# A change to a kernel

A Trainium2 kernel in Tile. Each change is traced through the code before it is run; then its result is given, and at the end why.

## The inputs

From the reference program:

~~~python
D_MODEL = 1024
BATCH = 1
SEQ = 1024
DEPTH = 1
DEC_BATCH = 1
DEC_SEQ = 64
PAST_LEN = 512
CHUNK = 64
LEFT_CHUNKS = 8
BAND = 512
N_HEADS_SB = 8
N_HEADS_CB = 8
HEAD_DIM = 64
WIDTH_SB = 512
WIDTH_CB = 512
REL_CLIP = 128
Q_BLOCK = 128
EPS = 1e-6
NEG_INF = -1e30
ATTN_SCALE = 0.125
IN_COLS = 6144
SPLIT_POINTS = (512, 1024, 1536, 2048, 2560, 3072, 3584, 4096, 5120)
kernel_name = "hybrid_stickbreak_chunkband_stream_step"
_drawn_inputs = setup_inputs
def setup_inputs(seed: int = 0) -> dict:
    key = jax.random.key(seed)
    ks = jax.random.split(key, 14)
    f = jnp.float32
    r = min(BAND, PAST_LEN)
    def nrm(k, shape, scale):
        return jax.random.normal(k, shape, f) * scale
    return {
        "x_prompt": nrm(ks[0], (BATCH, SEQ, D_MODEL), 1.0),
        "x_sample": nrm(ks[1], (DEC_BATCH, DEC_SEQ, D_MODEL), 1.0),
        "cache_sb_k": nrm(ks[2], (DEPTH, DEC_BATCH, PAST_LEN, N_HEADS_SB, HEAD_DIM), 1.0),
        "cache_sb_v": nrm(ks[3], (DEPTH, DEC_BATCH, PAST_LEN, N_HEADS_SB, HEAD_DIM), 1.0),
        "cache_cb_k": nrm(ks[4], (DEPTH, DEC_BATCH, r, N_HEADS_CB, HEAD_DIM), 1.0),
        "cache_cb_v": nrm(ks[5], (DEPTH, DEC_BATCH, r, N_HEADS_CB, HEAD_DIM), 1.0),
        "norm_w": 1.0 + nrm(ks[6], (DEPTH, D_MODEL), 0.05),
        "w_in": nrm(ks[7], (DEPTH, D_MODEL, IN_COLS), D_MODEL ** -0.5),
        "q_norm_w": 1.0 + nrm(ks[8], (DEPTH, HEAD_DIM), 0.05),
        "k_norm_w": 1.0 + nrm(ks[9], (DEPTH, HEAD_DIM), 0.05),
        "rel_bias": nrm(ks[10], (DEPTH, N_HEADS_CB, 2 * REL_CLIP + 1), 0.5),
        "w_proj_sb": nrm(ks[11], (DEPTH, WIDTH_SB, D_MODEL), WIDTH_SB ** -0.5),
        "w_proj_cb": nrm(ks[12], (DEPTH, WIDTH_CB, D_MODEL), WIDTH_CB ** -0.5),
        "w_out": nrm(ks[13], (DEPTH, D_MODEL, D_MODEL), D_MODEL ** -0.5),
    }
def setup_inputs(seed=0):
    import zlib
    import numpy as np
    out = dict(_drawn_inputs(seed))
    spreads = {}
    factors = {'cache_sb_k': 4.589, 'cache_cb_k': 3.275, 'q_norm_w': 8.0, 'rel_bias': 4.11}
    for name, (base, spread) in spreads.items():
        noise = np.random.default_rng([zlib.crc32(name.encode()), seed]).standard_normal(out[name].shape)
        drawn = base * np.exp(spread * noise) if base else spread * noise
        out[name] = jnp.asarray(drawn.astype(out[name].dtype))
    for name, factor in factors.items():
        out[name] = (out[name] * factor).astype(out[name].dtype)
    return out
~~~

## The kernel

This version passes the check below. Parts that the changes do not touch are left out, as marked.

~~~python
from contextlib import ExitStack
import concourse.bass as bass
import concourse.tile as tile
from concourse import mybir
from concourse._compat import with_exitstack
from concourse.masks import make_identity
F32 = mybir.dt.float32
F32R = mybir.dt.float32r
AF = mybir.ActivationFunctionType
OP = mybir.AluOpType
AX = mybir.AxisListType
PS = bass.MemoryType.PSUM
DR = bass.MemoryType.DRAM
D = 1024
KT = 8
NP = 1024
NS = 64
T = NP + NS
NT = 9
PAST = 512
NPAIR = 4
EPS = 1e-6
BIG = 1e30
CH = [(0, 384), (384, 768), (768, 1088)]
HF = T // 2
XC = [(0, 256), (256, HF)]
@with_exitstack
def hybrid_step_kernel(ctx: ExitStack, tc: tile.TileContext, x_prompt, x_sample, c_sbk, c_sbv, c_cbk, c_cbv,
                       norm_w, w_in, q_norm_w, k_norm_w, rel_bias, w_proj_sb, w_proj_cb, w_out,
                       y_p, y_s, o_sbk_p, o_sbv_p, o_cbk_p, o_cbv_p, o_sbk_s, o_sbv_s, o_cbk_s, o_cbv_s):
    nc = tc.nc
    V, A, G, TE, SP = nc.vector, nc.scalar, nc.gpsimd, nc.tensor, nc.sync
# ... lines 33 to 37 left out
    o_sbk_p, o_sbv_p, o_cbk_p, o_cbv_p, o_sbk_s, o_sbv_s, o_cbk_s, o_cbv_s = (
        a[0, 0].rearrange("t h d -> t (h d)")
        for a in (o_sbk_p, o_sbv_p, o_cbk_p, o_cbv_p, o_sbk_s, o_sbv_s, o_cbk_s, o_cbv_s))
    y_p, y_s = y_p[0], y_s[0]
    def rdma(out, in_):
        out, in_ = (a if isinstance(a, bass.AP) else a[:] for a in (out, in_))
        SP.dma_start(out.bitcast(F32), in_.bitcast(F32))
    def rows(t):
        return 128 if t < 8 else NS
    def tok(prompt, sample, t):
        return prompt[t * 128:(t + 1) * 128] if t < 8 else sample[:, :]
    def xc(t):
        return t * 128 if t < 4 else HF + (t - 4) * 128
    def pieces(a, b):
        out = []
        for c0, c1, n0 in ((0, 512, 0), (512, HF, NP), (HF, HF + 512, 512), (HF + 512, T, NP + 32)):
            x, y = max(a, c0), min(b, c1)
            if x < y:
                out.append((x - a, n0 + x - c0, y - x))
        return out
    dram = ctx.enter_context(tc.tile_pool(name="dram", bufs=1, space=DR))
    d_sbv = dram.tile([T, 512], F32, name="d_sbv")
    d_dv = dram.tile([T + PAST, 512], F32, name="d_dv")
    d_cbv = dram.tile([T, 512], F32, name="d_cbv")
    d_qT = {b: [dram.tile([128, 2, T], F32R, name=f"d_q{b}T{p}") for p in range(NPAIR)] for b in ("sb", "cb")}
    d_kT = {b: [dram.tile([128, 2, T], F32R, name=f"d_k{b}T{p}") for p in range(NPAIR)] for b in ("sb", "cb")}
    d_cT = {b: [dram.tile([128, 2, PAST], F32R, name=f"d_c{b}T{p}") for p in range(NPAIR)] for b in ("sb", "cb")}
    d_z = {b: [dram.tile([128, T], F32, name=f"d_z{b}{p}") for p in range(NPAIR)] for b in ("sb", "cb")}
    d_g = {b: [dram.tile([128, T], F32, name=f"d_g{b}{u}") for u in range(KT)] for b in ("sb", "cb")}
    d_o = {b: [[dram.tile([128, w], F32, name=f"d_o{b}{p}{h}") for h, w in enumerate((768, T - 768))]
               for p in range(NPAIR)] for b in ("sb", "cb")}
    d_rb = [dram.tile([128, 768], F32, name=f"d_rb{h}") for h in range(8)]
    consts = ctx.enter_context(tc.tile_pool(name="consts", bufs=1))
    def pad(pool, n):
        pool.tile([128, n // 4], F32, name=f"pad{n}", bufs=1)
    pad(consts, 96)
    ident = consts.tile([128, 128], F32, name="ident")
    make_identity(nc, ident)
    pad(consts, 64)
    wpool = ctx.enter_context(tc.tile_pool(name="wp", bufs=2))
    class Weights:
        def __init__(self):
            self.src, self.raw, self.sp = {}, {}, {}
        def load(self, key, pool, src, shape, extra="", nx=1):
            raw = pool.tile(shape, F32, name="wraw" + extra, bufs=nx if extra else 2)
            SP.dma_start(raw, src)
            self.raw[key] = (raw, pool, shape, extra)
        def hi(self, key):
            raw, pool, shape, extra = self.raw[key]
            h = pool.tile(shape, F32R, name="whi" + extra, bufs=2)
            A.activation(h, raw, AF.Copy)
            self.sp[key] = (h, None)
        def lo(self, key, eng=None):
            raw, pool, shape, extra = self.raw.pop(key)
            h = self.sp[key][0]
            l = pool.tile(shape, F32R, name="wlo" + extra, bufs=2)
            (eng or G).tensor_tensor(out=l, in0=raw, in1=h[:].bitcast(F32), op=OP.subtract)
            self.sp[key] = (h, l)
        def split(self, key, eng=None):
            self.hi(key)
            self.lo(key, eng)
    W = Weights()
    def load_unit(j):
        c = units[j][1]
        W.load(("u", j), wpool, w_in[:, c:c + 128].rearrange("(k p) n -> p k n", p=128), [128, KT, 128])
    xpool = ctx.enter_context(tc.tile_pool(name="xn", bufs=1, side="right"))
    x0 = xpool.tile([128, 4, T], F32R, name="xa")
    xm = xpool.tile([128, 2, 4, T], F32R, name="xm")
    x3 = xpool.tile([128, 4, T], F32R, name="xb")
    xhl = [[x0[:], xm[:, 0]], [xm[:, 1], x3[:]]]
    def xk(s, k):
        return xhl[s][k // 4][:, k % 4]
# ... lines 110 to 115 left out
    pairs += [("copy", 5120 + 128 * j, d_g["cb"][j:j + 2]) for j in range(0, 4, 2)]
    units = [("ev_act", 5120 + 128 * j, (AF.Copy, d_g["cb"][j])) for j in range(4, KT)]
    def put_t(dst, src):
        A.activation(dst[0], src, AF.Copy)
        V.tensor_tensor(out=dst[1], in0=src, in1=dst[0].bitcast(F32), op=OP.subtract)
    def make_t(tm, pool):
        x = lambda s, h, k, c: xhl[s][h][:, k, c * HF:(c + 1) * HF].bitcast(F32)
        def put(n, k, src):
            put_t([tm[n][s][:, k] for s in range(2)], src)
        def sub(a, b, k):
            d = pool.tile([128, HF], F32, name="d")
            V.tensor_tensor(out=d, in0=x(0, *a[:1], k, a[1]), in1=x(0, *b[:1], k, b[1]), op=OP.subtract)
            V.tensor_tensor(out=d, in0=d, in1=x(1, *a[:1], k, a[1]), op=OP.add)
            V.tensor_tensor(out=d, in0=d, in1=x(1, *b[:1], k, b[1]), op=OP.subtract)
            return d
        def less(h, c, d, k):
            e = pool.tile([128, HF], F32, name="d")
            V.tensor_tensor(out=e, in0=x(0, h, k, c), in1=d, op=OP.subtract)
            V.tensor_tensor(out=e, in0=e, in1=x(1, h, k, c), op=OP.add)
            return e
        def sums_of(k):
            d = sub((0, 1), (0, 0), k)
            yield 0, k, d
            d = less(1, 1, d, k)
            yield 1, k, d
            yield 3, k, less(1, 0, d, k)
            yield 2, k, sub((1, 1), (0, 1), k)
# ... lines 143 to 150 left out
    psF = ctx.enter_context(tc.tile_pool(name="af", bufs=2, space=PS))
    with ExitStack() as ph:
        sx = ExitStack()
        natx = sx.enter_context(tc.tile_pool(name="natx", bufs=2))
        pn = ph.enter_context(tc.tile_pool(name="pn", bufs=2, side="right"))
        p1x = ExitStack()
        p1 = p1x.enter_context(tc.tile_pool(name="p1", bufs=2))
        psA = ph.enter_context(tc.tile_pool(name="p1acc", bufs=1, space=PS))
        psT = ph.enter_context(tc.tile_pool(name="p1tr", bufs=2, space=PS))
        psK = ph.enter_context(tc.tile_pool(name="p1k", bufs=1, space=PS))
        TO = [8] + list(range(8))
        NB = [1024, 2560, 2816, 2048, 2304, 1280, 3072, 3328]
        nb = len(NB)
        xts, xns, hl, cks = {}, {}, {}, {}
        def load_x(t):
            xt = p1.tile([128, D], F32, name="xt", bufs=4)
            SP.dma_start(xt[:rows(t)], tok(x_prompt, x_sample, t))
            xts[t] = xt
        def load_nat(i, h):
            W.load((i, h), wpool if h == 0 else natx,
                   w_in[h * 512:(h + 1) * 512, NB[i]:NB[i] + 256].rearrange("(k p) n -> p k n", p=128),
                   [128, 4, 256], "" if h == 0 else "x")
        load_x(8)
        nw8 = pn.tile([8, 128], F32, name="nw8", bufs=1)
# ... lines 175 to 180 left out
        half = pn.tile([128, 8], F32, name="half", bufs=1)
        G.memset(half, -0.5)
        wqk = pn.tile([128, 2, 64], F32, name="wqk", bufs=1)
        rbs = {}
        def load_rb():
            rbs[0] = p1.tile([128, 8, 257], F32, name="ck", bufs=1)
            SP.dma_start(rbs[0], rel_bias[0:1].to_broadcast([128, 8, 257]))
        def make_rb(h):
            rb = rbs[0]
            rx = p1.tile([128, 768], F32, name="rx", bufs=3)
            V.tensor_scalar(rx[:, 0:512], rb[:, h, 256:257].to_broadcast([128, 512]), -1.0, None, op0=OP.mult)
            V.tensor_scalar(rx[:, 512:768], rb[:, h, 255::-1], -1.0, None, op0=OP.mult)
            SP.dma_start(d_rb[h], rx)
        def rsqrt(dst, src, scale, n):
            G.tensor_scalar(dst, src, scale, EPS, op0=OP.mult, op1=OP.add)
            G.tensor_tensor(out=dst, in0=dst, in1=half[:src.shape[0], :n], op=OP.pow)
        rst = {}
        def prep_s(t):
            r = rows(t)
            sq = p1.tile([128, D], F32, name="sq", bufs=1)
            ms = p1.tile([128, 1], F32, name="ms", bufs=4)
            rst[t] = p1.tile([128, 1], F32, name="rs", bufs=4)
            A.activation(sq[:r], xts[t][:r], AF.Square, accum_out=ms[:r])
            rsqrt(rst[t][:r], ms[:r], 1.0 / D, 1)
        def prep_a(t):
            r = rows(t)
            xt = xts.pop(t)
            xn = p1.tile([128, D], F32, name="xn", bufs=2)
            for c in (slice(0, 512), slice(512, D)):
                V.scalar_tensor_tensor(xn[:r, c], xt[:r, c], rst[t][:r], nw[:r, c], op0=OP.mult, op1=OP.mult)
            xns[t] = xn
        xs = pn.tile([128, KT, 128], F32R, name="xs", bufs=1)
        def prep_b(t):
            r = rows(t)
            xn = xns.pop(t)
            for hf in range(2):
                pt = psT.tile([128, 4, 128], F32, name="pt")
                for k in range(4):
                    TE.transpose(pt[:, k, :r], xn[:r, (hf * 4 + k) * 128:(hf * 4 + k + 1) * 128], ident[:r, :r])
                if t == 8:
                    s = xs[:, hf * 4:hf * 4 + 4]
                    A.activation(s[:, :, 0:64], pt[:, :, :r], AF.Copy)
                    V.tensor_tensor(out=s[:, :, 64:128], in0=pt[:, :, :r], in1=s[:, :, 0:64].bitcast(F32),
                                    op=OP.subtract)
                    continue
                h, l = (xhl[s][hf][:, :, xc(t):xc(t) + r] for s in range(2))
                A.activation(h, pt[:, :, :r], AF.Copy)
                V.tensor_tensor(out=l, in0=pt[:, :, :r], in1=h.bitcast(F32), op=OP.subtract)
        def fold(pool, ps):
            n = ps.shape[-1]
            lo = pool.tile([64, 256], F32, name="fl", bufs=1)
            A.activation(lo[:, :n], ps[64:128], AF.Copy)
            V.tensor_tensor(out=lo[:, :n], in0=ps[0:64], in1=lo[:, :n], op=OP.add)
            return lo
        def evac_nat(i, t, ps):
            r = rows(t)
            if t == 8:
                ps = fold(pn, ps)
            c0 = NB[i]
            grp = c0 // 512
            n0 = c0 % 512
            if grp in (2, 6):
                v = pn.tile([128, 256], F32, name="vst", bufs=3)
                A.activation(v[:r], ps[:r, :], AF.Copy)
# ... lines 245 to 253 left out
            sq = p1.tile([128, 256], F32, name="sqn")
            ms = p1.tile([128, 4], F32, name="msn")
            rs = p1.tile([128, 4], F32, name="rsn", bufs=3)
            qn = p1.tile([128, 4, 64], F32, name="qn", bufs=5)
            A.activation(qn[:r].rearrange("p h d -> p (h d)"), ps[:r, :], AF.Copy)
            A.activation(sq[:r], ps[:r, :], AF.Square)
            V.tensor_reduce(ms[:r], sq[:r].rearrange("p (h d) -> p h d", d=64), axis=AX.X, op=OP.add)
            rsqrt(rs[:r], ms[:r], 1.0 / 64, 4)
            return qn, rs
        def norm_nat(i, t, qn, rs):
            r = rows(t)
            n0 = NB[i] % 512
            isk = 1 if NB[i] // 512 == 5 else 0
            V.tensor_tensor(out=qn[:r], in0=qn[:r], in1=rs[:r, :, None].to_broadcast([r, 4, 64]), op=OP.mult)
            V.tensor_tensor(out=qn[:r], in0=qn[:r], in1=wqk[:r, None, isk, :].to_broadcast([r, 4, 64]),
                            op=OP.mult)
            if isk:
                if t == 8:
# ... lines 272 to 275 left out
        def post_nat(i, t, qn):
# ... lines 277 to 280 left out
            if t in (8, 4):
                hl[0] = p1.tile([128, 2, 2, 576], F32R, name="hl", bufs=3)
            h = hl[0]
            pt = psK.tile([128, 2, 128], F32, name="pk")
# ... lines 285 to 287 left out
            c = 512 if t == 8 else (t % 4) * 128
            o = slice(c, c + r)
            A.activation(h[:, :, 0, o], pt[:, :, :r], AF.Copy)
            V.tensor_tensor(out=h[:, :, 1, o], in0=pt[:, :, :r], in1=h[:, :, 0, o].bitcast(F32), op=OP.subtract)
            dst = (d_kT if isk else d_qT)["cb"]
# ... lines 293 to 297 left out
        def cache_load(b):
            src = c_sbk if b == "sb" else c_cbk
            ck = p1.tile([128, 4, 512], F32, name="ck", bufs=1)
            SP.dma_start(ck, src.rearrange("(t p) c -> p t c", p=128))
            cks[b] = ck
        def cache_pair(b, p):
            pt = psK.tile([128, 4, 128], F32, name="pc")
            for t in range(4):
                TE.transpose(pt[:, t], cks[b][:, t, p * 128:(p + 1) * 128], ident)
            h = p1.tile([128, 2, 512], F32R, name="hc", bufs=1)
            A.activation(h[:, 0], pt[:].rearrange("p t c -> p (t c)"), AF.Copy)
            V.tensor_tensor(out=h[:, 1], in0=pt[:].rearrange("p t c -> p (t c)"), in1=h[:, 0].bitcast(F32),
                            op=OP.subtract)
            rdma(d_cT[b][p], h)
        raws, blk, sums = {}, {}, {}
        def load_raw(n):
            if n >= 2 * len(pairs):
                if n == 2 * len(pairs):
                    load_unit(0)
                return
            i, h = divmod(n, 2)
            c = pairs[i][1]
            own = n % 3 == 2
            raws[n] = (natx if own else wpool).tile([128, 4, 256], F32, name="wrawx" if own else "wraw",
                                                    bufs=1 if own else 2)
            SP.dma_start(raws[n], w_in[h * 512:(h + 1) * 512, c:c + 256].rearrange("(k p) n -> p k n", p=128))
        def presum(n):
# ... lines 325 to 329 left out
            def total(x, y, op):
                d = ws.tile([128, 4, 128], F32, name="ws")
                V.tensor_tensor(out=d, in0=x, in1=y, op=op)
                return d[:]
            if s == 1:
                sums[1] = total(r1[:, :, b], r2[:, :, b], OP.add)
                sums[2] = total(sums[1], r1[:, :, a], OP.subtract)
            elif s == 4:
# ... lines 338 to 341 left out
        def prep(n):
            i, s = divmod(n, 7)
            if i >= len(pairs):
                return
            a, b = slice(0, 128), slice(128, 256)
            r1, r2 = raws[2 * i], raws[2 * i + 1] if s else None
            if s == 0:
# ... lines 349 to 353 left out
            else:
                src = sums[{1: 2, 2: 1, 4: 3, 6: 4}[s]]
            shape = [128, 2, 4, 128]
            if s in (2, 3, 4):
                t = natx.tile(shape, F32R, name="wlox" if s == 3 else "whix", bufs=2)
            else:
                t = wpool.tile(shape, F32R, name="whi" if s in (0, 5) else "wlo", bufs=2)
            A.activation(t[:, 0], src, AF.Copy)
            G.tensor_tensor(out=t[:, 1], in0=src, in1=t[:, 0].bitcast(F32), op=OP.subtract)
            blk[n] = t
# ... lines 364 to 366 left out
        idle = psK.tile([128, 4, 128], F32, name="pc")
        def beat(n):
            for k in range(n):
                TE.matmul(idle[:, k % 4], ident, ident, start=True, stop=True)
        beat(4)
        nwt = pn.tile([128, 8], F32, name="nwt", bufs=1)
        spread = [psF.tile([128, 512], F32, name="acc") for c in range(2)]
# ... lines 374 to 376 left out
        nw = p1.tile([128, D], F32, name="nw", bufs=1)
        for c in range(2):
            for k in range(4):
                TE.transpose(spread[c][:, k * 128:(k + 1) * 128],
                             nwt[:, 4 * c + k:4 * c + k + 1].to_broadcast([128, 128]), ident)
            V.tensor_copy(nw[:, c * 512:(c + 1) * 512], spread[c])
        beat(5)
        prep_s(8)
        prep_a(8)
        prep_s(0)
        prep_b(8)
        beat(3)
        prep_a(0)
        W.hi((0, 0))
        W.hi((0, 1))
        W.lo((0, 0), V)
        W.lo((0, 1), V)
        load_x(4)
        pend, raw1 = [], None
        def ready(j):
            if 2 < j < 7:
                prep_a(j + 1)
            prep_b(j)
            if j == 0:
                prep_s(1)
            if j < 3:
                prep_a(j + 1)
            if j + 2 < 8:
                prep_s(j + 2)
            if j + 5 < 8:
                load_x(j + 5)
        def product(ps, t, ns, k, n, first, last):
            w = W.sp[i, k // 4][n // (ns - 1)][:, k % 4]
            x = xs[:, k] if t == 8 else xk(n % 2, k)[:, xc(t):xc(t) + rows(t)]
            TE.matmul(ps, x, w, start=first, stop=last)
        for i in range(nb):
            for ti, t in enumerate(TO):
                r = rows(t)
                last = (i, ti) >= (nb - 1, NT - 3)
                ps = (psA if ti % 3 == 2 and not last else psF).tile([128, 512], F32, name="acc")[:, :256]
                ns = 2 if t == 8 else 3
                steps = [(k, n) for k in range(KT) for n in range(ns)]
                if i == 0:
                    steps.sort(key=lambda e: (e[1], e[0]))
                    if ti == 0:
                        part8, steps = steps[12:], steps[:12]
# ... lines 423 to 429 left out
                if i == 0 and ti == 0:
                    ps8 = ps
                    continue
                if i == 0 and ti == 1:
                    evac_nat(0, 8, ps8)
                if len(pend) >= 3 or (pend and pend[0][0] < i and ti > 3):
                    post_nat(*pend.pop(0))
                got = evac_nat(i, t, ps)
                if raw1:
# ... lines 439 to 459 left out
                if i >= 5 and p1x is not None and not pend and not raw1 and ti >= 3:
                    p1x.close()
                    p1x = None
                    tp = sx.enter_context(tc.tile_pool(name="tp", bufs=1))
                    pad(tp, 64)
                    tms = [[tp.tile([128, 4, HF], F32R, name=f"t{n}{s}") for s in "hl"] for n in range(4)]
                    ws = sx.enter_context(tc.tile_pool(name="ws", bufs=3))
                    tq = ph.enter_context(tc.tile_pool(name="tq", bufs=3))
# ... lines 468 to 497 left out
    with ExitStack() as ph:
        up = ph.enter_context(tc.tile_pool(name="a2u", bufs=3, side="right"))
        psB = ph.enter_context(tc.tile_pool(name="a2p", bufs=1, space=PS))
        LEAD, HB = 5, 4
        later = []
        def soon(n, f):
            later.append([n, f])
        def step():
            for e in later[:]:
                e[0] -= 1
                if e[0] < 0:
                    later.remove(e)
                    e[1]()
        def stores(pair, half, c, src, dst):
            a, b = XC[c]
            for o, n0, n in pieces(half * HF + a, half * HF + b):
                pair(dst[..., n0:n0 + n], src[..., o:o + n])
        def emit(i, w, half, c, src, ps):
# ... lines 516 to 518 left out
            if kind in ("sig", "silu", "copy"):
                sg = up.tile([128, 2, 288], F32R, name="hl", bufs=HB)[:, 0].bitcast(F32)
# ... lines 521 to 525 left out
            h = up.tile([128, 2, 288], F32R, name="hl", bufs=HB)
# ... lines 527 to 534 left out
            if ps:
                kf = up.tile([128, 288], F32, name="kf", bufs=2)
                V.tensor_copy(kf[:, :n], src[:, :n])
            def out():
                pt = psF.tile([128, 512], F32, name="acc")
                ko = up.tile([128, 2, 128], F32, name="ko", bufs=4)
# ... lines 541 to 543 left out
                if c == 1:
                    TE.transpose(pt[:32, 256:384], kf[:, 256:288], ident)
                    kos = up.tile([32, 128], F32, name="kos", bufs=2)
# ... lines 547 to 553 left out
        def dv_load(r0, rows_, cur, prev, c):
            a, b = (up.tile([128, 256], F32, name=x, bufs=3) for x in ("dva", "dvb"))
            if len(prev) == 1 and prev[0] is None:
                G.memset(a[0:1], 0.0)
                SP.dma_start(a[1:rows_], cur[0:rows_ - 1, c])
            else:
                o = 0
                for q in prev:
                    SP.dma_start(a[o:o + q.shape[0]], q[:, c])
                    o += q.shape[0]
            SP.dma_start(b[:rows_], cur[:, c])
            dvs.append((r0, rows_, c, a, b))
        def dv_sub():
            r0, r, c, a, b = dvs.pop(0)
            G.tensor_tensor(out=a[:r], in0=a[:r], in1=b[:r], op=OP.subtract)
            soon(0, lambda: SP.dma_start(d_dv[r0:r0 + r, c], a[:r]))
# ... lines 570 to 576 left out
        def dv_step(load):
            if load and dv_jobs:
                dv_load(*dv_jobs.pop(0))
            elif not load and (len(dvs) > 1 or dvs and not dv_jobs):
                dv_sub()
# ... lines 582 to 589 left out
        BANK = "1231223"
        for i in range(len(pairs)):
            bank, s1, u2, u3 = {}, {}, {}, {}
            for s in range(7):
# ... lines 594 to 604 left out
                for c, (a, b) in enumerate(XC):
                    m = b - a
                    if s < 3:
                        bank[BANK[s], c] = psB.tile([128, 512], F32, name=f"b{BANK[s]}{c}")
# ... lines 609 to 613 left out
                    if s == 0:
                        s1[c] = up.tile([128, 288], F32, name="s1")
                        A.activation(s1[c][:, :m], ps[:, :m], AF.Copy)
                    elif s in (1, 4):
                        u = up.tile([128, 288], F32, name="u2" if s == 1 else "u3")
# ... lines 619 to 637 left out
    ak = att.enter_context(tc.tile_pool(name="ak", bufs=2))
    pad(ak, 64)
    am = att.enter_context(tc.tile_pool(name="am", bufs=2))
    pad(am, 64)
    psZ = att.enter_context(tc.tile_pool(name="az", bufs=3, space=PS))
    psT = att.enter_context(tc.tile_pool(name="at", bufs=2, space=PS))
    psO = att.enter_context(tc.tile_pool(name="ao", bufs=1, space=PS))
    ab = att.enter_context(tc.tile_pool(name="ab", bufs=1))
    sbx = ExitStack()
    ax = sbx.enter_context(tc.tile_pool(name="axs", bufs=2))
    imp = ax.tile([128, NP], F32, name="imp", bufs=1)
    G.memset(imp[:, 0:896], 0.0)
    V.tensor_tensor_scan(imp[:, 896:1024], ident, ident, 0.0, op0=OP.max, op1=OP.max)
    ims = ax.tile([128, 576], F32, name="ims", bufs=1)
# ... lines 652 to 654 left out
    vl = ax.tile([128, NPAIR, 16], F32, name="vl", bufs=1)
    vrow = ax.tile([16, 512], F32, name="vrow", bufs=1)
    def load_vl():
        SP.dma_start(vrow[0:8], d_sbv[0:NP].rearrange("(t q) c -> t q c", q=128)[:, 127])
        SP.dma_start(vrow[8:9], d_sbv[T - 1:T])
    def make_vl():
        pt = psT.tile([128, 4, 128], F32, name="pt")
        for p in range(NPAIR):
            TE.transpose(pt[:, p, 0:9], vrow[0:9, p * 128:(p + 1) * 128], ident[0:9, 0:9])
        V.tensor_copy(vl[:, :, 0:9], pt[:, :, 0:9])
    deferred = []
    def flush(every=False):
        todo = deferred[:]
        deferred.clear()
        for n, f in todo:
            if n <= 0 or every:
                f()
            else:
                deferred.append((n - 1, f))
    def store_later(dst, src, n=0):
        deferred.append((0, lambda: G.dma_start(dst, src)))
    def place_k(dst, src, o0, o1, a, b):
        for hd in range(2):
            for m in range(2):
                rdma(dst[m * 64:m * 64 + 64, hd, a:b], src[hd * 64:hd * 64 + 64, m, o0:o1])
    def place_q(dst, src, o0, o1):
        for hd in range(2):
            h = slice(64 * hd, 64 * hd + 64)
            if o0 == NP:
                rdma(dst[h, :, h], src[h, :, o0:o1])
                continue
            for dup in range(2):
                rdma(dst[dup * 64:dup * 64 + 64, 2 * hd:2 * hd + 2, 0:o1 - o0], src[h, :, o0:o1])
    SQ, KS, VP, BI, st, wT, zts = {}, {}, {}, {}, {}, {}, {}
    sqs = am.tile([128, 2, 128], F32R, name="sqs", bufs=1)
    G.memset(sqs[:].bitcast(F32), 0.0)
    def alloc_q(key, ci):
        if ci == 3:
            SQ[key, 3] = sqs
        else:
            n = min(CH[ci][1], NP) - CH[ci][0]
            SQ[key, ci] = am.tile([128, 4, n], F32R, name=f"sq{ci}", bufs=2 if ci == 2 else 1)
        return SQ[key, ci]
    def alloc_k(key, s):
        if s:
            KS[key, 1] = ak.tile([128, 2, 576], F32R, name="kss", bufs=1)
        else:
            KS[key, 0] = ak.tile([128, 2, NP], F32R, name="ks", bufs=2)
        return KS[key, s]
    def load_v(b, p):
        src, cache, n0 = (d_dv, d_dv[NP:NP + PAST], NP + PAST) if b == "sb" else (d_cbv, c_cbv, NP)
        c = slice(p * 128, (p + 1) * 128)
        vp = am.tile([128, 8, 128], F32, name="vp", bufs=2)
        vs = am.tile([128, 5, 128], F32, name="vs", bufs=1)
        SP.dma_start(vp, src[0:NP, c].rearrange("(t q) c -> q t c", q=128))
        SP.dma_start(vs[:, 0:4], cache[:, c].rearrange("(t q) c -> q t c", q=128))
        SP.dma_start(vs[0:64, 4], src[n0:n0 + NS, c])
        VP[b, p] = (vp, vs)
    def load_q(b, p, ci):
        x, y = CH[ci] if ci < 3 else (NP, T)
        if ci < 3:
            y = min(y, NP)
        place_q(alloc_q((b, p), ci), d_qT[b][p][:], x, y)
    def load_k(b, p, s):
        if s:
            ks = alloc_k((b, p), 1)
            rdma(ks[:, :, 0:512], d_cT[b][p])
            rdma(ks[:, :, 512:576], d_kT[b][p][:, :, NP:T])
        else:
            place_k(alloc_k((b, p), 0), d_kT[b][p][:], 0, NP, 0, NP)
    def ev_act(func, dst, ci, a, b, ps):
        n = b - a
        sg = am.tile([128, 384], F32, name="sg", bufs=3)
        A.activation(sg[:, :n], ps[:, :n], func)
        for o, n0, m in pieces(a, b):
            store_later(dst[:, n0:n0 + m], sg[:, o:o + m])
    KIND = {"ev_act": ev_act}
# ... lines 732 to 747 left out
    def run_fill():
        for j, (kind, c, args) in enumerate(units):
            wh, wl = W.sp.pop(("u", j))
            for ci, (a, b) in enumerate(CH):
                ps = psF.tile([128, 512], F32, name="acc")
                for k in range(KT):
                    for n, (w, x) in enumerate(((wh, 0), (wh, 1), (wl, 0))):
                        TE.matmul(ps[:, :b - a], w[:, k], xk(x, k)[:, a:b], start=k == 0 and n == 0,
                                  stop=k == KT - 1 and n == 2)
                        if ci == k == n == 0 and j + 1 == len(units):
                            load_og("sb", 0, late["y"])
                            late["tbx"] = ExitStack()
                            late["tbp"] = late["tbx"].enter_context(tc.tile_pool(name="tbp", bufs=1, side="right"))
# ... lines 761 to 776 left out
        late["tbt"] = xpool.tile([128, KT, T], F32, name="xm")
# ... lines 778 to 781 left out
    def og(b, s, p):
        return xhl[s][s][:, p] if b == "sb" else late["og"][s][:, p]
    def tb(u):
        return late["tbt"][:, u]
    def load_proj(i):
        if i < 8:
            w = w_proj_sb if i < 4 else w_proj_cb
            c = (i % 4) * 256
            if i < 4:
                W.load(("p", i), wpool, w[:, c:c + 256].rearrange("(k p) n -> p k n", p=128), [128, 4, 256])
                return
            raw = wpool.tile([128, 4, 256], F32, name="wraw")
            for g in range(2):
                n = 512 * g + 128 * (i - 4)
                SP.dma_start(raw[:, :, 128 * g:128 * g + 128], w[:, n:n + 128].rearrange("(k p) n -> p k n", p=128))
            W.raw["p", i] = (raw, wpool, [128, 4, 256], "")
    ots = {}
    def load_og(b, ci, stage, ps=range(NPAIR)):
        a, e = CH[ci]
        for p in ps:
            if b == "sb":
                ots[ci, p] = stage.tile([128, 384], F32, name="ot", bufs=4)
            elif p % 2 == 0:
                t = stage.tile([128, 2, 384], F32, name="ot", bufs=2)
                ots[ci, p], ots[ci, p + 1] = t[:, 0], t[:, 1]
            SP.dma_start(ots[ci, p][:, :e - a], d_o[b][p][ci // 2][:, a - 768 * (ci // 2):e - 768 * (ci // 2)])
            when[b, ci, p] = tick[0]
    def og_hi(b, ci, p):
        a, e = CH[ci]
        A.activation(og(b, 0, p)[:, a:e], ots[ci, p][:, :e - a], AF.Copy)
    def og_lo(b, ci, p):
        a, e = CH[ci]
        ot = ots.pop((ci, p))
        (V if p % 2 and (b, ci) not in (("cb", 0), ("cb", 1)) else G).tensor_tensor(out=og(b, 1, p)[:, a:e], in0=ot[:, :e - a],
                                          in1=og(b, 0, p)[:, a:e].bitcast(F32), op=OP.subtract)
    def make_og(b, ci):
        for p in range(NPAIR):
            og_hi(b, ci, p)
            og_lo(b, ci, p)
    gts = {}
    def load_gate(pool, name, key, us, ci):
        a, e = CH[ci]
        gts[key] = pool.tile([128, 2, 384], F32, name=name, bufs=2)
        for w, d in enumerate(us):
            SP.dma_start(gts[key][:, w, :e - a], d[:, a:e])
    def proj_sb(pool):
# ... lines 828 to 831 left out
        for j, (i, ci) in enumerate(order):
# ... lines 833 to 839 left out
            for uu in range(2):
                cw = slice(uu * 128, uu * 128 + 128)
                ps = psF.tile([128, 512], F32, name="acc")
# ... lines 843 to 855 left out
    def load_gcb(j):
        if j < 12:
            i, ci = divmod(j, 3)
            load_gate(*((late["tbp"], "gt") if j % 4 < 2 else (late["y"], "ot")), ("cb", j),
                      (d_g["cb"][i], d_g["cb"][i + 4]), ci)
    def sig(j):
        if j < 12:
            a, e = CH[j % 3]
            t = gts["cb", j][:, :, :e - a]
            A.activation(t, t, AF.Sigmoid)
    def proj_cb(j):
# ... lines 867 to 878 left out
        if ci:
            ps = late["psB"].tile([128, 2, 512], F32, name=f"b{ci + 1}")
            pp = [ps[:, uu] for uu in range(2)]
        else:
            pp = [late["psA"].tile([128, 512], F32, name=f"b1{uu}") for uu in range(2)]
# ... lines 884 to 895 left out
    def kept(u, a, e):
        hh, hl = late["h"][u // 4]
        return hh[:, u % 4, a:e], hl[:, u % 4, a:e], tb(u)[:, a:e]
    def keep_hi(j):
        i, ci = divmod(j, 3)
        a, e = CH[ci]
        for u, z in ((i, 512), (i + 4, NP)):
            if a < min(e, z):
                hh, _, f = kept(u, a, min(e, z))
                A.activation(hh, f, AF.Copy)
    def keep_lo(j):
        i, ci = divmod(j, 3)
        a, e = CH[ci]
        for u, z in ((i, 512), (i + 4, NP)):
            if a < min(e, z):
                hh, hl, f = kept(u, a, min(e, z))
                G.tensor_tensor(out=hl, in0=f, in1=hh.bitcast(F32), op=OP.subtract)
    def sums_h(k):
        f, tk = late["tbt"], late["tk"][k]
        x = lambda h, c: f[:, k + 4 * h, 512 * c:512 * c + 512]
        d = [psF.tile([128, 512], F32, name="acc")[:] for _ in range(2)]
        def high(n):
            for j in range(2):
                A.activation(tk[:, 0, n + j], d[j], AF.Copy)
        def low(n):
            for j in range(2):
                V.tensor_tensor(out=tk[:, 1, n + j], in0=d[j], in1=tk[:, 0, n + j].bitcast(F32), op=OP.subtract)
# ... lines 923 to 927 left out
        V.tensor_tensor(out=d[1], in0=x(1, 1), in1=d[0], op=OP.subtract)
        V.tensor_tensor(out=d[0], in0=x(1, 0), in1=d[1], op=OP.subtract)
# ... lines 930 to 936 left out
    def fill(n):
        back = min(owed[0], 3)
        n += back
        owed[0] -= back
        while n > 0:
            if prog[0] == len(units) - 2 and "sb" not in late:
                owed[0] += n
                return
            v = next(gen, None)
            if not v:
                return
            n -= 1
    seq = [(b, p, t, hd) for b in ("sb", "cb") for p in range(NPAIR) for t in [8] + list(range(8))
           for hd in range(2) if t < 8 or hd == 0]
    def band(b, t):
        if t == 8:
            return 0, 576
        if b == "sb":
            return 0, (t + 1) * 128
        k0 = max(0, t - 4)
        return k0, (t + 1 - k0) * 128
    def qk(i):
        b, p, t, hd = seq[i]
        key = (b, p)
# ... lines 961 to 963 left out
        be = am.tile([128, NP], F32, name="be", bufs=5)
# ... lines 965 to 968 left out
        if b == "cb":
            kp = am.tile([128, 4], F32, name="sm", bufs=6)
            bt = BI[2 * p + hd] if t < 8 else BI["s", p]
            off = 0 if t == 8 else 640 - n
        for j, (x, y) in enumerate(hs):
            z = psZ.tile([128, 512], F32, name="z")
# ... lines 975 to 986 left out
    def soft(i):
        n = band(*seq[i][::2])[1]
        be, kp = st[i]
        j = 1 if n > 512 else 0
        A.activation(be[:, :n], be[:, :n], AF.Exp, bias=kp[:, j:j + 1], scale=-1.0, accum_out=kp[:, 2:3])
    def mid(i):
        b, p, t, hd = seq[i]
        r = 128
        k0, n = band(b, t)
        be, kp = st[i]
        if b == "sb":
            im = ims[:] if t == 8 else imp[:, NP - n:NP]
            V.tensor_tensor_scan(be[:r, n - 1::-1], be[:r, n - 1::-1], im[:, ::-1], 0.0, op0=OP.mult, op1=OP.max)
        else:
            V.reciprocal(kp[:r, 3:4], kp[:r, 2:3])
            A.activation(be[:r, :n], be[:r, :n], AF.Copy, scale=kp[:r, 3:4])
    def wbase(b, j):
        return max(0, 2 * j - 4) if b == "cb" and j < 4 else 0
    flip = [0]
    def tr(i):
# ... lines 1007 to 1017 left out
        for g, kbs in groups.items():
            wk = (b, p, j, hd, g)
            if wk not in wT:
                wT[wk] = ak.tile([128, 4, 256], F32, name="wT", bufs=6)
            w = wT[wk]
            pt = psT.tile([128, 4, 128], F32, name="pt")
# ... lines 1024 to 1038 left out
    def load_z(b, p, j):
        zt = ak.tile([128, 256], F32, name="zt", bufs=4)
        nq = 256 if j < 4 else 64
        SP.dma_start(zt[:, :nq], d_z[b][p][:, 256 * j:256 * j + nq])
        zts[b, p, j] = zt
    def av(b, p, j):
        o = psO.tile([128, 256], F32, name="o")
# ... lines 1046 to 1097 left out
    def load_bias(h):
        bt = ab.tile([128, 640], F32, name="bias", bufs=4)
        src = d_rb[h][0:1, 127:128]
        SP.dma_start(bt, bass.AP(tensor=src.tensor, offset=src.offset, ap=[[767, 128], [1, 640]]))
# ... lines 1102 to 1104 left out
        if h % 2:
            bs = BI["s", h // 2] = ab.tile([128, 576], F32, name="bsm", bufs=1)
# ... lines 1107 to 1118 left out
    FP = 180
# ... lines 1120 to 1129 left out
    LAG = 4
    avq = []
    for i in range(len(seq) + LAG + 2):
        m = 0
        if i < len(seq):
            b, p, t, hd = seq[i]
            if b == "cb" and p == 0 and t == 8 and hd == 0:
                sbx.close()
                yst = ExitStack()
                late["y"] = yst.enter_context(tc.tile_pool(name="ay", bufs=2))
# ... lines 1140 to 1175 left out
    hp = ctx.enter_context(tc.tile_pool(name="hp", bufs=1))
    wslot = lambda n, dt=F32: hp.tile([128, 4, 256], dt, name=f"wo{n}")
# ... lines 1178 to 1180 left out
    tk = late["tk"] = [hp.tile([128, 2, 4, 512], F32R, name=f"tk{k}") for k in range(3)]
    late["h"] = {0: [hp.tile([128, 4, 512], F32R, name=f"h0{s}") for s in "hl"]}
    m4 = ExitStack()
    gp = m4.enter_context(tc.tile_pool(name="ogc", bufs=1))
    late["og"] = [gp.tile([128, NPAIR, T], F32R, name=f"og{s}") for s in range(2)]
    late["y"] = m4.enter_context(tc.tile_pool(name="p4", bufs=2))
    oraw, oblk, osum = {}, {}, {}
    def w_quarter(i, r, w):
        c = 512 * i + 256 * w
        return w_out[512 * r:512 * r + 512, c:c + 256].rearrange("(k p) n -> p k n", p=128)
    def load_ow(n, pool, name, bufs=None):
        oraw[n] = pool.tile([128, 4, 256], F32, name=name, bufs=bufs)
        SP.dma_start(oraw[n], w_quarter(*n))
    _lp = load_proj
    def load_proj(i):
        if i < 8:
            _lp(i)
        else:
            load_ow((0, i - 8, 0), wpool, "wraw", 2)
    OP_ = [0, 3, 2, 1, 4, "b", 5, 6]
    def prep_o(n, eng=G):
# ... lines 1202 to 1206 left out
        def total(name, x, y, op):
            d = (late["ev"][1][:, 8:12] if name is None
                 else late["ow2"].tile([128, 4, 256], F32, name=name, bufs=1)[:])
            V.tensor_tensor(out=d, in0=x, in1=y, op=op)
            return d
# ... lines 1212 to 1221 left out
        if q % 4 < 2:
            h, l = (wpool.tile([128, 4, 256], F32R, name=x, bufs=2) for x in ("whi", "wlo"))
# ... lines 1224 to 1226 left out
        eng.tensor_tensor(out=l, in0=src, in1=h[:].bitcast(F32), op=OP.subtract)
        oblk[n] = (h, l)
    late["o"] = prep_o
    for ci in range(3):
# ... lines 1231 to 1233 left out
        if ci == 2:
# ... lines 1235 to 1237 left out
            late["h"][1] = [xpool.tile([128, 4, T], F32R, name=f"x{s}") for s in "ab"]
# ... lines 1239 to 1244 left out
    psA = late["psA"] = ctx.enter_context(tc.tile_pool(name="o5", bufs=1, space=PS))
    late["psB"] = m4.enter_context(tc.tile_pool(name="p5", bufs=1, space=PS))
# ... lines 1247 to 1270 left out
    psB = ctx.enter_context(tc.tile_pool(name="o6", bufs=1, space=PS))
    ow1 = late["ow"] = ctx.enter_context(tc.tile_pool(name="ow1", bufs=2))
    s1 = [ow1.tile([128, 2, 256], F32, name="s1", bufs=2) for _ in range(2)]
    hs = ow1.tile([128, KT, 128], F32R, name="hs", bufs=1)
    load_ow((0, 0, 1), ow1, "qraw", 2)
    load_ow((0, 1, 1), ow1, "qraw", 2)
    ow = late["ow2"] = ctx.enter_context(tc.tile_pool(name="ow2", bufs=2))
    slots = [ow.tile([128, 2, 256], F32, name="xr", bufs=2) for _ in range(2)]
    osum[1] = wsum[2][:]
    tk.append(ow1.tile([128, 2, 4, 512], F32R, name="tk3", bufs=1))
    def parts_hs():
        f = late["tbt"][:, :, NP:T]
        A.activation(hs[:, :, 0:64], f, AF.Copy)
        G.tensor_tensor(out=hs[:, :, 64:128], in0=f, in1=hs[:, :, 0:64].bitcast(F32), op=OP.subtract)
    def last_sums():
# ... lines 1286 to 1295 left out
        late["ev"] = xpool.tile([128, 34, 256], F32, name="xm")
        late["ev"] = [late["ev"][:, 17 * j:17 * j + 17] for j in range(2)]
    xrs = {}
    def load_r(i, w, half, c=0, eng=A):
        cs = slice(512 * i + 256 * w, 512 * i + 256 * w + 256)
        if half is None:
            xrs[i, w, None, 0] = ow.tile([64, 256], F32, name="xs", bufs=1)
            eng.dma_start(xrs[i, w, None, 0], x_sample[:, cs])
            return
        xr = xrs[i, w, half, c] = slots.pop(0)
        slots.append(xr)
        a = 512 * half + 256 * c
        eng.dma_start(xr, x_prompt[a:a + 256, cs].rearrange("(t q) n -> q t n", q=128))
    def store_y(i, w, half, c, y):
        cs = slice(512 * i + 256 * w, 512 * i + 256 * w + 256)
        a = 512 * half + 256 * c
        A.dma_start(y_p[a:a + 256, cs].rearrange("(t q) n -> q t n", q=128), y)
# ... lines 1313 to 1316 left out
    OB = {0: 1, 1: 2, 2: 3, 3: 1, 4: 2, 5: 2, 6: 3}
# ... lines 1318 to 1320 left out
    def parts():
        ev, ev2 = late["ev"]
        return ([ev[:, 2 * c:2 * c + 2] for c in range(2)], [ev[:, 4 + 2 * c:6 + 2 * c] for c in range(2)],
                [e[:, 12 + 2 * j:14 + 2 * j] for j in range(2) for e in (ev, ev2)])
    for i in range(2):
# ... lines 1326 to 1328 left out
        for q, s in enumerate(OP_):
# ... lines 1330 to 1332 left out
            if i == 0:
# ... lines 1334 to 1338 left out
                elif q == 6:
                    load_ow((1, 1, 1), ow1, "qraw", 2)
            wh, wl = oblk.pop(n)
            if n == 0:
                first = wh, wl
            for c in range(2) if s != "b" else ():
                if s < 3:
                    bank[OB[s], c] = (psB if s else psA).tile([128, 2, 256], F32, name=f"b{OB[s]}{c}")
                ps = bank[OB[s], c]
                for t in range(2):
                    ts_ = slice((2 * c + t) * 128, (2 * c + t) * 128 + 128)
                    for k in range(4):
                        for e, (xs_, wt_) in enumerate(((0, wh), (1, wh), (0, wl))):
# ... lines 1352 to 1354 left out
                if s == 0:
                    A.activation(s1[c], p, AF.Copy)
                    if n == 0 and c == 0:
                        next(tjobs)
# ... lines 1359 to 1364 left out
                elif s == 1:
                    V.tensor_tensor(out=u2[c], in0=p, in1=s1[c], op=OP.add)
                elif s == 4:
                    V.tensor_tensor(out=u3[c], in0=p, in1=s1[c], op=OP.add)
                    V.tensor_tensor(out=u3[c], in0=bank[3, c][:], in1=u3[c], op=OP.add)
                if s in (3, 4, 5, 6):
                    w, half = {3: (0, 0), 4: (1, 1), 5: (1, 0), 6: (0, 1)}[s]
                    ys.append(ys.pop(0))
                    y = ys[-1]
                    x = {3: xrs.pop((i, w, half, c)) if s == 3 else None, 4: None, 5: s1[c], 6: u2[c]}[s]
                    if s == 4:
                        p, x = u3[c], xrs.pop((i, 1, 1, c))
                    V.tensor_tensor(out=y, in0=p, in1=x, op=OP.add)
                    store_y(i, w, half, c, y)
            for s_, wh, wl in ([] if n == 0 else [(0,) + first, (3, wh, wl)] if n == 1 else
                               [(s, wh, wl)] if s in (0, 3, "b", 5) else []):
                w = 0 if s_ in (0, 3) else 1
                r = 0 if s_ in (0, "b") else 1
                if r == 0:
                    sam[w] = (psB.tile([128, 2, 256], F32, name="b20")[:, 0] if n < 2
                              else psF.tile([128, 512], F32, name="acc")[:, :256])
# ... lines 1386 to 1389 left out
                if r == 1:
                    cs = slice(512 * i + 256 * w, 512 * i + 256 * w + 256)
                    lo = ow.tile([64, 256], F32, name="fl", bufs=1)
                    A.activation(lo, sam[w][64:128], AF.Copy)
                    V.tensor_tensor(out=lo, in0=sam[w][0:64], in1=lo, op=OP.add)
                    V.tensor_tensor(out=lo, in0=lo, in1=xrs.pop((i, w, None, 0)), op=OP.add)
                    A.dma_start(y_s[:, cs], lo)
            if s == "b":
                for c in range(2):
                    for w, half, x in ((1, 0, s1), (0, 1, u2)):
                        V.tensor_tensor(out=x[c], in0=x[c], in1=xrs.pop((i, w, half, c)), op=OP.add)
                continue
            for nxt in {3: ((i, 1, 1),), 1: ((i, 1, 0),), 2: ((i, 0, 1),), 5: ((1, 0, 0),) if i == 0 else ()}.get(s, ()):
                for c in range(2):
# ... lines 1404 to 1408 left out
_INS = ['x_prompt', 'x_sample', 'cache_sb_k', 'cache_sb_v', 'cache_cb_k', 'cache_cb_v', 'norm_w', 'w_in',
        'q_norm_w', 'k_norm_w', 'rel_bias', 'w_proj_sb', 'w_proj_cb', 'w_out']
_OUTS = [(1, 1024, 1024), (1, 64, 1024),
         (1, 1, 1024, 8, 64), (1, 1, 1024, 8, 64), (1, 1, 512, 8, 64), (1, 1, 512, 8, 64),
         (1, 1, 64, 8, 64), (1, 1, 64, 8, 64), (1, 1, 64, 8, 64), (1, 1, 64, 8, 64)]
def kernel(**inputs):
# ... lines 1415 to 1420 left out
    for name in _INS:
        a = _np.ascontiguousarray(inputs[name])
        arrays[f"in_{name}_dram"] = a
        args.append(nc.dram_tensor(f"in_{name}_dram", a.shape, mybir.dt.from_np(a.dtype),
                                   kind="ExternalInput").ap())
    for i, shape in enumerate(_OUTS):
        args.append(nc.dram_tensor(f"out_{i}_dram", shape, F32, kind="ExternalOutput").ap())
# ... lines 1428 to 1432 left out
~~~

## The check

Each version is built for the chip and then run in the instruction-level simulator with its race detector on. The run must end, and the outputs must be finite and agree with the reference within bounds. A version can fail by a data race, a semaphore race, a deadlock, NaN or inf, wrong values, a read of memory that it has not written, or a refusal by the build. The simulator fills memory that was never written with NaN and refuses most reads of bytes that still belong to an earlier tile. Tile gives a tile its slot at its first write; tiles of one tag take their slots in the order in which the code first writes them, while other ready work may be reordered; a deadlock over slots is found when the kernel is built.

## Change 1, to the kernel above

~~~diff
--- before.py
+++ after.py
@@ -82,10 +82,12 @@
             raw = pool.tile(shape, F32, name="wraw" + extra, bufs=nx if extra else 2)
             SP.dma_start(raw, src)
             self.raw[key] = (raw, pool, shape, extra)
-        def hi(self, key):
+        def hi(self, key, cuts=1):
             raw, pool, shape, extra = self.raw[key]
             h = pool.tile(shape, F32R, name="whi" + extra, bufs=2)
-            A.activation(h, raw, AF.Copy)
+            for j in range(cuts):
+                k = slice(4 // cuts * j, 4 // cuts * (j + 1))
+                A.activation(h[:, k], raw[:, k], AF.Copy)
             self.sp[key] = (h, None)
         def lo(self, key, eng=None):
             raw, pool, shape, extra = self.raw.pop(key)
@@ -202,15 +204,17 @@
             rst[t] = p1.tile([128, 1], F32, name="rs", bufs=4)
             A.activation(sq[:r], xts[t][:r], AF.Square, accum_out=ms[:r])
             rsqrt(rst[t][:r], ms[:r], 1.0 / D, 1)
-        def prep_a(t):
+        def prep_a(t, halves=(0, 1)):
             r = rows(t)
-            xt = xts.pop(t)
-            xn = p1.tile([128, D], F32, name="xn", bufs=2)
-            for c in (slice(0, 512), slice(512, D)):
-                V.scalar_tensor_tensor(xn[:r, c], xt[:r, c], rst[t][:r], nw[:r, c], op0=OP.mult, op1=OP.mult)
-            xns[t] = xn
+            if t not in xns:
+                xns[t] = p1.tile([128, D], F32, name="xn", bufs=2)
+            for hf in halves:
+                c = slice(512 * hf, 512 * hf + 512)
+                V.scalar_tensor_tensor(xns[t][:r, c], xts[t][:r, c], rst[t][:r], nw[:r, c], op0=OP.mult, op1=OP.mult)
+            if halves[-1] == 1:
+                del xts[t]
         xs = pn.tile([128, KT, 128], F32R, name="xs", bufs=1)
-        def prep_b(t):
+        def prep_b(t, between=None):
             r = rows(t)
             xn = xns.pop(t)
             for hf in range(2):
@@ -220,6 +224,8 @@
                 if t == 8:
                     s = xs[:, hf * 4:hf * 4 + 4]
                     A.activation(s[:, :, 0:64], pt[:, :, :r], AF.Copy)
+                    if hf:
+                        between()
                     V.tensor_tensor(out=s[:, :, 64:128], in0=pt[:, :, :r], in1=s[:, :, 0:64].bitcast(F32),
                                     op=OP.subtract)
                     continue
@@ -240,8 +246,9 @@
             grp = c0 // 512
             n0 = c0 % 512
             if grp in (2, 6):
-                v = pn.tile([128, 256], F32, name="vst", bufs=3)
-                A.activation(v[:r], ps[:r, :], AF.Copy)
+                v = ps if t == 8 else pn.tile([128, 256], F32, name="vst", bufs=3)
+                if t < 8:
+                    A.activation(v, ps, AF.Copy)
                 dst = d_sbv if grp == 2 else d_cbv
                 SP.dma_start(dst[t * 128:t * 128 + r, n0:n0 + 256], v[:r])
                 if grp == 2:
@@ -384,10 +391,10 @@
         prep_s(8)
         prep_a(8)
         prep_s(0)
-        prep_b(8)
+        prep_b(8, lambda: prep_a(0, (0,)))
         beat(3)
-        prep_a(0)
-        W.hi((0, 0))
+        prep_a(0, (1,))
+        W.hi((0, 0), 1)
         W.hi((0, 1))
         W.lo((0, 0), V)
         W.lo((0, 1), V)
@@ -1374,6 +1381,13 @@
                     x = {3: xrs.pop((i, w, half, c)) if s == 3 else None, 4: None, 5: s1[c], 6: u2[c]}[s]
                     if s == 4:
                         p, x = u3[c], xrs.pop((i, 1, 1, c))
+                    if (i, s, c) == (1, 6, 1):
+                        a = 512 * half + 256 * c
+                        for t, eng in ((0, A), (1, SP)):
+                            V.tensor_tensor(out=y[:, t], in0=p[:, t], in1=x[:, t], op=OP.add)
+                            eng.dma_start(y_p[a + 128 * t:a + 128 * t + 128,
+                                              512 * i + 256 * w:512 * i + 256 * w + 256], y[:, t])
+                        continue
                     V.tensor_tensor(out=y, in0=p, in1=x, op=OP.add)
                     store_y(i, w, half, c, y)
             for s_, wh, wl in ([] if n == 0 else [(0,) + first, (3, wh, wl)] if n == 1 else
~~~

### Trace

**1. The diff in order.**
- `Weights.hi` gains `cuts=1`. The single Copy over the whole of `h` becomes a loop over `slice(4 // cuts * j, 4 // cuts * (j + 1))` on dim 1 (tags `whi`, `whix`).
- `prep_a` takes `halves`. It allocates `xns[t]` once and drops `xts[t]` when the last half is 1.
- `prep_b` takes `between`, called for t == 8 at hf == 1, between the ScalarE copy and the VectorE subtract.
- In `evac_nat`, the t == 8 value for groups 2 and 6 is the folded tile itself (tag `fl`, bufs=1) instead of a copy in `vst`.
- The calls change: `prep_b(8, lambda: prep_a(0, (0,)))`, `prep_a(0, (1,))`, `W.hi((0, 0), 1)`.
- The final output block at (i, s, c) == (1, 6, 1) is added and stored as two 128-row pieces, on the A and SP queues.

**2. `hi` on the natural weights.** `load_nat` passes shape `[128, 4, 256]`. With cuts=1, `4 // 1 * 0 = 0` and `4 // 1 * 1 = 4`, so k = slice(0, 4). `h[:, 0:4]` is all four entries of dim 1, or 1024 fp32 per partition. `W.hi((0, 0), 1)` therefore issues the same single Copy as before, and `lo` then reads a fully written `h`. The projections `("p", i)` also have `[128, 4, 256]`, both through `W.load` and through the hand-written `W.raw["p", i]`. They close the same way.

**3. Does every caller of `hi` have 4 in dim 1?** `load_unit` does not: `W.load(("u", j), wpool, ..., [128, KT, 128])` with KT = 8.
- Here `h = pool.tile([128, 8, 128], F32R, name="whi")` is 4096 bytes per partition.
- The loop has one trip, with k = slice(0, 4). The Copy writes `h[:, 0:4]`, elements 0 to 511, bytes 0 to 2047.
- `h[:, 4:8]`, bytes 2048 to 4095, has no writer in `hi`. Before the change, `A.activation(h, raw, AF.Copy)` wrote all eight.

**4. Is the unwritten half read?** `lo` contains `tensor_tensor(out=l, in0=raw, in1=h[:].bitcast(F32), op=OP.subtract)`. Its `h[:]` covers all 1024 elements, so the subtract reads bytes 2048 to 4095. `run_fill` reads them again: `wh, wl = W.sp.pop(("u", j))`, followed by `TE.matmul(ps[:, :b - a], w[:, k], ...)` for k in range(KT). For k = 0 to 3 the stationary slice is written. For k = 4 to 7 it is not.

**5. Does the unit key really pass through `hi`?** The calls that split units are in left-out lines. The printed class fills `self.sp` only in `hi` and `lo`, `lo` takes `self.sp[key][0]` from `hi`, and `split` calls `hi(key)` with the default cuts. `run_fill` pops `("u", j)` from `W.sp`, and `load_unit` fills `W.raw`. The printed route from one to the other is `hi`, and its old signature took no cuts argument, so an unchanged caller gets cuts=1. Units number four (j = 4 to 7 of `d_g["cb"]`), so the case is reached.

**6. What do those bytes hold?** Tag `whi` in `wpool` has bufs=2. Its slots were held earlier by the natural weights and by the `prep` blocks `[128, 2, 4, 128]`, also 4096 bytes. The upper half of the slot still belongs to such an earlier tile and was never written under the new one. The simulator refuses most reads of bytes that still belong to an earlier tile. Had the bytes been fresh they would be NaN, but the slots are reused. The first such read is the subtract in `lo`, or the matmul at k = 4 if that is reached first. Either one is a read of bytes that the tile has not written.

**7. `prep_a` in halves.** `prep_s(8)`, `prep_a(8)` and `prep_s(0)` come first, so `rst[0]` has its writer before the new early half.
- In `prep_b(8, ...)`, `xns.pop(8)` runs, and at hf = 1 the lambda runs `prep_a(0, (0,))`. It takes the second `xn` slot of two and writes columns 0 to 511. `halves[-1]` is 0, so `xts[0]` stays.
- `prep_a(0, (1,))` finds `0 in xns`, writes 512 to 1023 and deletes `xts[0]`.
- `nw` was written by the two `V.tensor_copy` calls before.
- `prep_b(0)` then reads a complete tile.

Could VectorE block in a cycle? The early half waits on `rsqrt` of tile 0 on GpSimd, which depends on ScalarE's Square, issued before `prep_b`. Neither waits for the remaining `xs` subtract, so there is no cycle. Other calls of `prep_b` use `between=None` with t < 8, which never calls it.

**8. `evac_nat` with `fl`.** For t == 8, `fold` returns `lo`, `[64, 256]`, all 256 columns written because n = 256. r = 64, so `v[:r]` is in range. The SP store reads the SBUF tile, and the next `fold` in the one slot waits for that read through Tile's release. For t < 8, `A.activation(v, ps, AF.Copy)` has 128 × 256 on both sides and r = 128. The lines after `if grp == 2:` are partly left out; what they do with `v` cannot be judged here.

**9. The last store.** At s = 6, (w, half) = (0, 1) and a = 512 + 256 = 768. The pieces are rows 768 to 895 and 896 to 1023, columns 512 to 767. That equals the rearranged `(t q)` store. `y[:, t]` is `[128, 256]`, and each DMA depends on its own add, on disjoint HBM rows. The add takes `p` (its assignment is left out; for s = 6 it stands for the bank) and `x = u2[c]` in SBUF, so at most one tensor input is in PSUM, which the Trainium skill's PSUM page requires of VectorE. The `continue` skips only the old add and `store_y`.

**10. Weighing.** Steps 7 to 9 leave no fault in the printed lines. Steps 3 to 6 leave one that every schedule meets: the default `hi` covers 4 of the 8 k-blocks of a unit, and `lo` reads all 8. It builds, since slices and shapes are legal. Because the slots are reused, a refused read of another tile's bytes is expected ahead of NaN in an output or wrong sums. The forecast is a failure by reading unwritten or stale memory.

Verdict before the run: it reads memory that it has not written, or goes out of bounds (chance of passing: 3 in 100).

### Result

The version read memory that it had not written, or went out of bounds.

~~~text
RuntimeError: Attempt to read data for sbuf tensor whi_7078 (id: 796) accessed memory that's potentially conflicting with
  - whi_6773 (line 367, id: 768)
~~~

## Trying a fix

Steps 3 to 6 found this fault. The message names a `whi` tile, `whi_7078`, read where its bytes still conflict with the earlier `whi_6773`: the upper half of a unit's `[128, KT, 128]` tile, which `slice(0, 4)` leaves unwritten. The cuts have to follow `shape[1]`.

~~~diff
--- before.py
+++ after.py
@@ -87,5 +87,5 @@
             h = pool.tile(shape, F32R, name="whi" + extra, bufs=2)
             for j in range(cuts):
-                k = slice(4 // cuts * j, 4 // cuts * (j + 1))
+                k = slice(shape[1] // cuts * j, shape[1] // cuts * (j + 1))
                 A.activation(h[:, k], raw[:, k], AF.Copy)
             self.sp[key] = (h, None)
~~~

With `cuts=1` the slice is now 0 to 8 for a unit and 0 to 4 for a natural or projection weight, so `hi` writes the whole tile before `lo` and the matmuls read it. No tile, slot or instruction is added. The remaining risk is a second fault hidden behind this one, in the left-out lines of `evac_nat` that use the folded `v`, or in the final split store; the printed parts of both look sound. Chance of passing: 90 in 100.

The patched version passed the check.

The pass confirms that writing dim 1 up to `shape[1]` cures the fault, though the patched version was not run on a chip. It adds no ordering and gives up no part of the change. Every printed call of `hi` has `cuts` equal to 1, so the run did not test a real split; one also needs `cuts` to divide `shape[1]`. The printed lines show no second place to mend.

## Why change 1 failed

The rule comes from the stated check: most reads of bytes that still belong to an earlier tile are refused, so a tile needs a writer for every element that such a read takes. Before the change, the whole-tile `A.activation(h, raw, AF.Copy)` gave that for any shape. That the refused read is the subtract in `lo` is likely; the message does not print the instruction.

On hardware, by the code, nothing writes k-blocks 4 to 7 of the high part, so the matmuls would take stale high parts. `lo` subtracts the same stale values from `raw`, so the low part would offset them against the high part of x; what remains wrong is their product with the low part of x and the rounding of the larger low part (not run).

The trace in hindsight. The forecast before the run was right. Steps 3 and 4 decided it, and they hold. The refused read and the pass after a patch to the slice alone bear out step 5's inference that units reach `hi` through calls in left-out lines. The message also settles step 6's choice in favour of a refused read of an earlier tile's bytes over NaN.

Steps 8 and 9 left the later use of `v` and the assignment of `p` to left-out lines. The patched version keeps the changes of steps 7 to 9, so its pass supports their closure in the simulator.

To carry over. When one whole-tile write in a shared helper becomes a loop of slices, multiply the slice bound out against the shape each caller passes, and compare the written range with what the next reader takes.
